# A change to a kernel

A Trainium2 kernel in raw Bass. Each change is traced through the code before it is run; then its result is given, and at the end why.

## The inputs

From the reference program:

~~~python
D_MODEL = 1024
BATCH = 1
SEQ = 256
DEPTH = 2
GRID_W = 64
CTX_LEN = 256
HEAD_DIM = 64
N_HEADS_A = 8
N_KV_A = 2
N_HEADS_B = 8
N_HEADS_C = 8
N_KV_C = 2
MIX_WIDTH = HEAD_DIM * (N_HEADS_A + N_HEADS_B + N_HEADS_C)
Q_BLOCK = 128
NB_ROWS = 8
NB_COLS = 16
WINDOW = 128
ROPE_THETA = 10000.0
EPS = 1e-6
IN_SIZES = (
    N_HEADS_A * HEAD_DIM, N_KV_A * HEAD_DIM, N_KV_A * HEAD_DIM,
    N_HEADS_B * HEAD_DIM, N_HEADS_B * HEAD_DIM, N_HEADS_B * HEAD_DIM,
    N_HEADS_C * HEAD_DIM, N_KV_C * HEAD_DIM, N_KV_C * HEAD_DIM,
    MIX_WIDTH,
)
IN_WIDTH = sum(IN_SIZES)
NSA_HEADS = 8
NSA_KV_GROUPS = 2
NSA_REP = NSA_HEADS // NSA_KV_GROUPS
CMP_LEN = 32
CMP_STRIDE = 16
CMP_HIDDEN = 128
SEL_BLOCK = 64
SEL_TOPK = 16
WINDOW_2 = 512
MOBA_HEADS = 8
MOBA_BLOCK = 256
MOBA_TOPK = 3
D_FF = 2816
NEG = -1e30
TINY = 1e-30
FORCE_BONUS = 1e4
NSA_WIDTH = NSA_HEADS * HEAD_DIM
NSA_KV_WIDTH = NSA_KV_GROUPS * HEAD_DIM
MOBA_WIDTH = MOBA_HEADS * HEAD_DIM
def setup_inputs(seed=0):
    out = dict(first_inputs(seed))
    for name, value in second_inputs(seed + 1).items():
        if name != "x":
            out[name + "_2"] = value
    return out
def setup_inputs(seed=0):
    import zlib
    import numpy as np
    out = dict(_drawn_inputs(seed))
    spreads = {}
    factors = {'q_norm_a': 8.0,
     'k_norm_a': 8.0,
     'rpb_b': 8.0,
     'sink_c': 8.0,
     'ffn1_norm_2': 8.0,
     'mix_norm_2': 8.0,
     'cmpk_pos_2': 8.0,
     'cmpv_pos_2': 12.953,
     'ffn2_norm_2': 8.0,
     'final_norm_2': 31.999}
    for name, (base, spread) in spreads.items():
        noise = np.random.default_rng([zlib.crc32(name.encode()), seed]).standard_normal(out[name].shape)
        drawn = base * np.exp(spread * noise) if base else spread * noise
        out[name] = __import__('jax').numpy.asarray(drawn.astype(out[name].dtype))
    for name, factor in factors.items():
        out[name] = (out[name] * factor).astype(out[name].dtype)
    return out
~~~

## The kernel

This version passes the check below. Parts that the changes do not touch are left out, as marked.

~~~python
from contextlib import ExitStack
from dataclasses import asdict, dataclass
import numpy as np
import concourse.bass as bass
from concourse import mybir
F32 = mybir.dt.float32
F32R = mybir.dt.float32r
ACT = mybir.ActivationFunctionType
ALU = mybir.AluOpType
AX = mybir.AxisListType
P = 128
D = 1024
# ... lines 13 to 65 left out
def block1_stages(l):
    ctx = l == 0
    nq = 4 if ctx else 2
# ... lines 69 to 76 left out
    def turn(m):
        return Stage("turn" + m, l, turns=0 if m == "B" else nq + 2)
# ... lines 79 to 84 left out
            qkv("A"), gate("A"), turn("A"), attn("A"),
            qkv("B"), wout("A"), gate("B"), turn("B"), attn("B"),
            qkv("C"), wout("B"), gate("C"), turn("C"), attn("C"), wout("C")]
def block2_stages():
    down = Stage("down1", 0, panels=DOWN_PANELS, steps=4, ticks=DOWN_PANELS + 3)
    return [Stage("up1", 0, panels=FT, steps=FT, ticks=FT), down,
            Stage("norm2", 0, norms=1, xtiles=8),
            Stage("cmp_kv", 0, panels=1, steps=1, ticks=1, turns=2),
            Stage("nsa_g", 0, panels=1, steps=1, ticks=1), Stage("nsa_q", 0, panels=2, steps=1, ticks=2, tiles=1),
            Stage("nsa_kv", 0, panels=4, steps=4, ticks=4, tiles=1),
            Stage("moba_qkv", 0, panels=6, steps=3, ticks=6, tiles=3),
            Stage("turn_nsa", 0, turns=4), Stage("cmp_attn", 0, cmps=1),
            Stage("turn_moba", 0, turns=4),
            Stage("attn", 0, panels=2 * D // PW, ticks=2 * D // PW, units=24, groups=12, pairs=8),
            Stage("merge", 0, panels=D // PW, steps=D // PW, ticks=D // PW, merges=4),
            Stage("out", 0, panels=4, steps=4, ticks=4),
            Stage("norm3", 0, norms=1, xtiles=8), Stage("up2", 0, panels=FT, steps=FT, ticks=FT),
            Stage("down2", 0, panels=DOWN_PANELS, steps=4, ticks=DOWN_PANELS + 3),
            Stage("next_norm", 0, norms=1, xtiles=8)]
def plan():
    one = {}
    at = dict.fromkeys(COUNTED, 0)
    for l in range(LAYERS):
        for s in block1_stages(l):
            s.at = dict(at)
            one[s.name, l] = s
            uses = asdict(s)
            for c in COUNTED:
                at[c] += uses[c]
    at["norms"] += 1
    two = {}
    start = dict(at)
    for s in block2_stages():
        s.at = dict(at)
        two[s.name] = s
        uses = asdict(s)
        for c in COUNTED:
            at[c] += uses[c]
    per_layer = {c: at[c] - start[c] for c in COUNTED}
    return one, two, start, per_layer
ONE, TWO, START2, PER_LAYER = plan()
def tick_tables():
    of_panel, of_step = {}, {}
    for s in [*ONE.values(), *TWO.values()]:
        p, q, t = s.at["panels"], s.at["steps"], s.at["ticks"]
        if s.name.startswith("down"):
            ends = sorted({*DOWN_STEP_ENDS, *((i + 1) * NB for i in range(DOWN_PANELS))})
            for i in range(DOWN_PANELS):
                of_panel[p + i] = t + ends.index((i + 1) * NB) + 1
            for i, e in enumerate(DOWN_STEP_ENDS):
                of_step[q + i] = t + ends.index(e) + 1
            assert len(ends) == s.ticks
            continue
        for i in range(s.panels):
            of_panel[p + i] = t + (i + 1) * s.ticks // s.panels
        for i in range(s.steps):
            of_step[q + i] = t + -(-(i + 1) * s.ticks // s.steps)
    return of_panel, of_step
PANEL_TICK, STEP_TICK = tick_tables()
ADA_SET = {s.at["panels"] + r for s in ONE.values() if s.name.startswith(("ada", "attn")) for r in range(s.panels)}
NSA_G = TWO["nsa_g"].at["panels"]
PLAIN = {NSA_G, TWO["nsa_kv"].at["panels"] + 1, TWO["nsa_kv"].at["panels"] + 3}
UNSPLIT = ADA_SET | PLAIN
def split_index(n):
    return n - sum(a < n for a in UNSPLIT)
def raw_index(n):
    return n - sum(a < n for a in PLAIN)
RAWS = [n for n in range(START2["panels"], START2["panels"] + PER_LAYER["panels"]) if n not in PLAIN]
SPLITS = [n for n in range(START2["panels"] + PER_LAYER["panels"] + 4) if n not in UNSPLIT]
def qkv_places(mixer, j):
    if mixer == "B":
        return [((Q1, K1, V1)[j // 2], (j % 2) * PW, 0, PW)]
    return [(Q1, j * PW, 0, PW)] if j < 2 else [(K1, 0, 0, P), (V1, 0, P, P)]
def bcast(ap, axis, n):
    dims = [list(d) for d in ap.ap]
    return bass.AP(ap.tensor, ap.offset, dims[:axis] + [[0, n]] + dims[axis:])
ROPED2 = 2 * LAYERS
def turn_slots(m, nq):
    if m == "B":
        slots = [[], [], [], []]
# ... lines 165 to 172 stand in the diff
ENTRY = LAYERS
RESTS = 3
DVE_START2, DVE_LAYER = 191, 77
POOL_ENTRY = 7
PANELS = START2["panels"] + LAYERS * PER_LAYER["panels"]
SPARE = 2
assert START2["panels"] % 2 == 0 and PER_LAYER["panels"] % 2 == 0
assert START2["steps"] % 2 == 0 and PER_LAYER["steps"] % 2 == 0
CONST = {}
_at = 0
for _name, _n in (("ones", P), ("sel", 2), ("eps", 1), ("ident", P),
                  ("cos1", TT * HD), ("sin1", TT * HALF), ("nsin1", TT * HALF),
                  ("cos2", TT * HALF), ("sin2", TT * HALF), ("nsin2", TT * HALF),
                  ("cosc", HALF), ("sinc", HALF), ("nsinc", HALF),
                  ("cmp_add", TT * NCMP), ("cmp_keep", TT * NCMP), ("head_of", NH), ("fold", 32), ("mask", 448), ("window", 5 * P)):
    CONST[_name] = (_at, _at + _n)
    _at += _n
NCONST = _at
NKEPT, NMASK = CONST["mask"][0], CONST["mask"][1] - CONST["mask"][0]
BIASES = 2 * 512
NFIRST = CONST["eps"][1]
SMALL1 = {"norm_w": (0, 8), "ada_b": (8, 32), "qn": (32, 96), "kn": (96, 160), "sink": (160, 168)}
NSMALL1 = 168
SMALL2 = {"n1": (0, 8), "n2": (8, 16), "n3": (16, 24), "pos": (24, 56), "w2k": (56, 120), "w2v": (120, 184),
          "n1_next": (184, 192)}
NSMALL2 = 192
NSMALLG = 16 + 2 * KT
Q1, K1, V1 = 0, 2048, 4096
Q2, KC2, KS2, VS2, M2 = 0, 1024, 1536, 2048, 2560
PT0 = 0
def program(nc, ctx, xin, smallg, small1, small2, consts, rpb, weights, out):
    def sb(name, cols, dt=F32):
        return ctx.enter_context(nc.sbuf_tensor(name, [P, cols], dt))
    def sem(name):
        return ctx.enter_context(nc.semaphore(name))
    raw = sb("raw_panels", 2 * PAN)
    whi = sb("panels_hi", 2 * PAN, F32R)
    wlo = sb("panels_lo", 2 * PAN, F32R)
    xT = sb("xT", KT * 2 * T)
    NACT = 2048 + FT * T
    acts = sb("acts", 2 * NACT, F32R)
    ahi, alo = acts[:, 0:NACT], acts[:, NACT:2 * NACT]
    tok = sb("token_major", 3 * 2048)
    work = sb("work", 2560)
    qT = sb("qT_split", 2 * 2048, F32R)
    kT = sb("kT_split", 2 * 2048, F32R)
    gates = sb("gates", 2048)
    bias = sb("near_bias", BIASES + 5 * P)
    cst = sb("consts_sb", NKEPT)
    sm1 = sb("small1_sb", LAYERS * NSMALL1)
    sm2all = sb("small2_layers", LAYERS * NSMALL2)
    sm2 = sb("small2_sb", NSMALL2)
    smg = sb("smallg_sb", NSMALLG)
    mod = sb("modulation", LAYERS * 48)
    moda = sb("modulation_scale", LAYERS * 16)
    rs = sb("token_scale", T)
    rcol = sb("token_scale_columns", 2)
    warm = sb("table_scratch", 1)
    stats = sb("softmax_stats", 8 * 8)
    maskr = sb("masks_rounded", NMASK, F32R)
    hstat = sb("head_stats", 40)
    gT = sb("branch_gates", 48)
    cmpw = sb("cmp_work", 256)
    csil = sb("silu_c", KT * 32)
    cstat = sb("cmp_stats", 16)
    pcT = gates[:, 1280:1280 + T]
    vblk = gates[:, 1536:1536 + 4 * P]
    kcp = sb("cmp_keys", 2 * 4 * NCMP, F32R)
    glu = sb("cmp_hidden", 32 + P)
    kct = sb("cmp_keys_tok", 2 * P)
    psum = ctx.enter_context(nc.psum_tensor("bank", [P, 8 * 512], F32))
    banks = [psum[:, i * 512:(i + 1) * 512] for i in range(8)]
    def const(name, rows=slice(0, P)):
        a, b = CONST[name]
        return cst[rows, a:b]
    ident, ones, eps = const("ident"), const("ones"), const("eps")
    loaded = [sem(f"panel_loaded{i}") for i in range(2)]
    hi_ready, lo_ready = sem("panel_hi_ready"), sem("panel_lo_ready")
    tick, tile_done = sem("pe_panel_or_step_done"), sem("token_tile_projected")
    freed = sem("projection_banks_freed")
# ... lines 253 to 694 left out
    def _(act):
# ... lines 696 to 707 left out
        def round_panel(n):
            round_half(n, 0)
            round_half(n, 1)
# ... lines 711 to 721 left out
        def modulate_first(k, n):
# ... lines 723 to 738 left out
            round_panel(n + 1)
# ... lines 740 to 782 left out
        def attention(blk, mixer, with_ctx, st):
            steps, pairs = attention_plan(blk, mixer, with_ctx)
            g0, p0 = st.at["groups"], st.at["pairs"]
            late = late_gate(mixer, st.layer) if blk == 1 else 0
# ... lines 787 to 845 left out
        for l in range(LAYERS):
            wctx = l == 0
            nq = 4 if wctx else 2
# ... lines 849 to 859 left out
            for m in MIX1:
                def qkv(m):
                    st = ONE["qkv" + m, l]
                    s, tiles = st.at["steps"] - 1, st.at["tiles"]
                    for j in range(st.panels):
                        n = st.at["panels"] + j
                        if j in pairs_of(m):
                            round_panel(n + 2)
                            continue
                        s += 1
                        if j - 1 in pairs_of(m):
# ... lines 871 to 873 left out
                            if m == "B" and j < 4:
# ... lines 875 to 882 left out
                                round_panel(n + 2)
# ... lines 884 to 891 left out
                            round_panel(n + 2)
# ... lines 893 to 896 left out
                        if m == "A" and j < 2:
                            round_panel(n + 2)
# ... lines 899 to 912 left out
                        if m == "C":
                            round_panel(n + 2)
# ... lines 915 to 926 left out
                def wout(m):
                    st = ONE["wout" + m, l]
                    for q in range(4):
# ... lines 930 to 948 left out
                        if q % 2:
                            n = st.at["panels"] + q // 2 + 2
                            round_panel(n)
# ... lines 952 to 956 left out
                def gate(m):
                    st = ONE["gate" + m, l]
                    b = ONE["turn" + m, l].at["turns"]
                    slots = turn_slots(m, nq)
                    for j in range(2):
                        n, s = st.at["panels"] + j, st.at["steps"] + j
                        for kind, tt in slots[2 * j] + slots[2 * j + 1] * j:
# ... lines 964 to 967 left out
                        for c in range(1 if j and late_gate(m, l) else 2):
# ... lines 969 to 971 left out
                        for kind, tt in slots[1] if j == 0 else ():
                            turns_hi(b, *((q_turned(0, tt), HD ** -0.5) if kind == "q" else (k_turned(0, m, tt),)))
                            b += 1
                        if j == 0:
                            round_panel(n + 2)
# ... lines 977 to 988 left out
        for layer in range(LAYERS):
# ... lines 990 to 1040 left out
            q0, kv0, m0 = (TWO[x].at["panels"] for x in ("nsa_q", "nsa_kv", "moba_qkv"))
            round_panel(q0)
# ... lines 1043 to 1052 left out
            act.activation(gate_rows, step_banks(s)[0], ACT.Copy).then_inc(freed, 1)
            round_panel(q0 + 1)
            def tokens(name, c):
                st = TWO[name]
                s, n = st.at["steps"] + c, st.at["panels"] + 2 * c + (2 if name == "nsa_kv" else 1)
                if name == "nsa_kv":
                    act.wait_ge(freed, now(freed, s + 2))
                else:
                    act.wait_ge(freed, now(freed, s))
                for tt in range(TT):
                    act.wait_ge(*((tick, now(tick, PANEL_TICK[n])) if tt else (tile_done, now(tile_done, st.at["tiles"] + c + 1))))
                    bank, scale = step_banks(s)[tt], rcol[:, tt:tt + 1]
                    if name == "nsa_q":
                        e = act.activation(tok[:, Q2 + tt * 512:Q2 + (tt + 1) * 512], bank[:, :], ACT.Identity, scale=scale)
                    elif name == "nsa_kv":
                        dst = tok[:, KS2:KS2 + 1024].rearrange("p (c t w) -> p c t w", c=2, t=2)[:, :, tt, :]
                        e = act.activation(dst.rearrange("p c (j w) -> p c j w", j=2),
                                           bank[:, :].rearrange("p (j c w) -> p c j w", j=2, c=2), ACT.Identity, scale=scale)
                    else:
                        a = M2 + tt * 1536 + c * 512
                        e = act.activation(tok[:, a:a + 512], bank[:, :], ACT.Identity, scale=scale)
                e.then_inc(freed, 1)
            def compress_out(j):
                s = TWO["nsa_kv"].at["steps"] + 2 * j + 1
                begin(s)
                act.activation(compress_rows(j), step_banks(s)[0][:, 0:P], ACT.Copy).then_inc(freed, 1)
            def compress_gelu(j):
                act.wait_ge(folded, now(folded, j + 2))
                dst, src = glu[:, 0:32], step_banks(TWO["nsa_kv"].at["steps"] + 2 * j + 1)[1][:, 0:32]
                if j == 1:
                    dst = glu[:, 32:32 + P].rearrange("p (g r c) -> p g r c", g=2, r=4)
                    src = bcast(src.rearrange("p (g c) -> p g c", g=2), 2, 4)
                act.activation(dst, src, ACT.Gelu_apprx_tanh).then_inc(fold_out, 1)
            round_panel(kv0)
            b = st.at["turns"]
            x2 = gates[:, 0:4 * 272].rearrange("p (k t) -> p k t", k=4)
            for tt in range(TT):
                src = tile4(turn_bank(b)[:, :], 4)
                o = 1 - tt
                turns(b, (x2[0:HD, :, tt * P:(tt + 1) * P], src[0:HD]),
                      (x2[HD:P, :, tt * P - tt:tt * P + P - 1], src[HD:P, :, o:P]))
                b += 1
            act.wait_ge(folded, now(folded, 1))
            for tt in range(TT):
                e = act.activation(gT[:, tt * 24:(tt + 1) * 24], step_banks(TWO["nsa_g"].at["steps"])[1][:, tt * 24:(tt + 1) * 24],
                                   ACT.Sigmoid, scale=rcol[:, tt:tt + 1])
            e.then_inc(fold_out, 1)
            tokens("nsa_q", 0)
            round_panel(kv0 + 2)
            begin(TWO["nsa_kv"].at["steps"])
            act.sem_inc(freed, 1)
            compress_out(0)
            round_panel(m0)
            tokens("nsa_kv", 0)
            compress_out(1)
            compress_gelu(0)
            b = TWO["turn_nsa"].at["turns"]
            round_panel(m0 + 1)
            act.wait_ge(cm_pe, now(cm_pe, 1))
            act.activation(kct[0:32, 0:HD], banks[7][0:32, 0:HD], ACT.Copy).then_inc(cm_act, 1)
            compress_gelu(1)
            round_panel(m0 + 2)
            for tt in range(TT):
                turns_hi(b, q_turned(0, tt), HD ** -0.5)
                b += 1
            tokens("moba_qkv", 0)
            round_panel(m0 + 3)
            for tt in range(TT):
                turns_hi(b, k_turned(0, "nsa", tt))
                b += 1
            act.wait_ge(cm_pe, now(cm_pe, 2))
            act.activation(cmp_keys_part(0, 0), cmp_keys_from(0), ACT.Copy)
            act.activation(cmp_keys_part(0, 1), cmp_keys_from(1), ACT.Copy).then_inc(cm_act, 1)
            round_panel(m0 + 4)
            tokens("moba_qkv", 1)
            round_panel(m0 + 5)
            act.wait_ge(cm_dve, now(cm_dve, 3))
            act.activation(cmpw[:, :], cmpw[:, :], ACT.Exp).then_inc(cm_act, 1)
            b = TWO["turn_moba"].at["turns"]
            for tt in range(TT):
# ... lines 1133 to 1141 stand in the diff
            st = TWO["merge"]
            for j in range(4):
                act.wait_ge(merge_scaled, now(merge_scaled, 2 * j + 2))
                for c in range(2):
                    g = merge_gate_place(2 * j + c)
                    act.activation(g, g, ACT.Sigmoid).then_inc(merge_gate, 1)
                round_half(st.at["panels"] + j + 2, 0)
                act.wait_ge(merged, now(merged, st.at["merges"] + j + 1))
                act.activation(ahi[:, H2 + 2048 + j * 512:H2 + 2048 + (j + 1) * 512],
                               work[:, (j % 2) * 1024 + 512:(j % 2) * 1024 + 1024], ACT.Copy).then_inc(mhi_ready, 1)
                round_half(st.at["panels"] + j + 2, 1)
            st = TWO["out"]
            for j in range(4):
                if j < RESTS:
                    residual_rest(st.at["steps"] + j, 1.0)
                round_half(st.at["panels"] + j + 2, 0)
                act.wait_ge(freed, now(freed, st.at["steps"] + j + 1))
                norm_hi(small("n3"), (2 * j, 2 * j + 1))
                round_half(st.at["panels"] + j + 2, 1)
            norm_root(TWO["norm3"].at["norms"])
            up(TWO["up2"], FT)
            down(TWO["down2"], small("n1_next"))
            k = TWO["next_norm"].at["norms"]
            if layer < LAYERS - 1:
                norm_root(k)
            else:
                act.wait_ge(suma_done, now(suma_done, k))
                root(cstat[:, 8:12], banks[7][:, 0:4])
            Place.layer = None
    @block.vector
    def _(dve):
        chain = Chain(dve_chain)
        Place.layer = Place.turn = None
        def split_half(n, h):
            if n in UNSPLIT:
                return
            dve.wait_ge(hi_ready, now(hi_ready, 2 * split_index(n) + h + 1))
            a, b = h * PAN // 2, (h + 1) * PAN // 2
            dve.tensor_tensor(slot_lo(n, a, b), raw_of(n, a, b),
                              slot_hi(n, a, b).bitcast(F32), ALU.subtract).then_inc(lo_ready, 1)
        def split_panel(n):
            split_half(n, 0)
            split_half(n, 1)
        def begin(s):
            dve.wait_ge(tick, now(tick, STEP_TICK[s]))
            dve.wait_ge(freed, now(freed, s))
        def inverse(dst, k):
            dve.wait_ge(std_ready, now(std_ready, k))
            return dve.reciprocal(dst, dst)
        def second_norm(k):
            st = ONE["wout" + MIX1[-1], 0]
            n = st.at["panels"] + 3
            def normed(kt):
                half = x_normed(kt)[:, 0:T]
                dve.tensor_tensor(half, half, banks[7][:, 0:T], ALU.mult).then_inc(tile_ready, 1)
            def latents_lo(kt):
                dve.wait_ge(xhi_ready, 8 * k + kt + 1)
                i = 48 + kt * 2
                dve.scalar_tensor_tensor(act_x(alo, 1, kt, 0, T), x_normed(kt)[:, 0:T], mod[:, i:i + 1],
                                         act_x(ahi, 1, kt, 0, T).bitcast(F32), ALU.add, ALU.subtract).then_inc(x_split, 1)
            scaled_c(2, 0, 3)
            scaled_c(3, 0, 4)
            inverse(cstat[:, 0:4], 3).then_inc(inv_cols, 1)
            dve.wait_ge(xl_ready, KT)
            dve.wait_ge(scale_rows, 1)
            normed(0)
            normed(1)
            latents_lo(0)
            normed(2)
            latents_lo(1)
            begin(st.at["steps"] + 3)
            residual_c(3, 1).then_inc(freed, 1)
            latents_lo(2)
            normed(4)
            latents_lo(3)
            normed(6)
            latents_lo(4)
            scaled_c(2, 1, st.at["steps"] + 3)
            scaled_c(3, 1, st.at["steps"] + 4)
            inverse(cstat[:, 4:8], 4).then_inc(inv_cols, 1)
# ... lines 1222 to 1308 left out
        def attention(blk, mixer, with_ctx, st):
            steps, pairs = attention_plan(blk, mixer, with_ctx)
            g0, p0 = st.at["groups"], st.at["pairs"]
            late = late_gate(mixer, st.layer) if blk == 1 else 0
# ... lines 1313 to 1316 left out
            for i in range(len(steps) + 6):
                j = i - 4
                if 0 <= j < len(steps) and steps[j].last:
# ... lines 1320 to 1327 left out
                    elif blk == 1:
# ... lines 1329 to 1469 left out
        for l in range(LAYERS):
# ... lines 1471 to 1488 left out
            def head_norm(j, split=None):
# ... lines 1490 to 1492 left out
                if split is not None and not wctx:
                    split_half(split, 0)
# ... lines 1495 to 1500 left out
                if split is not None:
                    split_half(split, 0 if wctx else 1)
# ... lines 1503 to 1511 left out
                if split is not None and wctx:
                    split_half(split, 1)
# ... lines 1514 to 1535 left out
            def rotate(j):
                if j == 2:
                    rope_tiles(K1, 0, 2, dup=True)
                elif j is not None:
# ... lines 1540 to 1583 left out
            def gate(m):
                b = ONE["turn" + m, l].at["turns"]
                slots = turn_slots(m, nt)
                for j in range(2):
                    for kind, tt in slots[2 * j] + slots[2 * j + 1]:
# ... lines 1589 to 1594 left out
                    if j == 0 and late_gate(m, l):
                        split_panel(n)
                    if j == 1 and not late_gate(m, l):
# ... lines 1598 to 1658 left out
        for layer in range(LAYERS):
# ... lines 1660 to 1725 left out
            def rotate(tt, what):
# ... lines 1727 to 1730 left out
                elif what == "nsa_k":
# ... lines 1732 to 1737 left out
            q0, kv0, m0 = (TWO[x].at["panels"] for x in ("nsa_q", "nsa_kv", "moba_qkv"))
# ... lines 1739 to 1761 left out
            split_panel(m0)
# ... lines 1763 to 1766 left out
            split_panel(m0 + 1)
# ... lines 1768 to 1771 left out
            split_panel(m0 + 2)
            for tt in range(TT):
                turns_lo(b + tt, b + tt - 2, q_turned(0, tt), q_turned(1, tt), HD ** -0.5)
            split_panel(m0 + 3)
# ... lines 1776 to 1784 left out
            split_panel(m0 + 4)
# ... lines 1786 to 1794 left out
            split_panel(m0 + 5)
# ... lines 1796 to 1820 left out
            split_panel(m0 + 6)
# ... lines 1822 to 1866 left out
    def _(pe):
# ... lines 1868 to 1896 left out
        def feature_major_rest(n, bank, m, rhs, inputs=None, blocks=range(NB)):
# ... lines 1898 to 1954 left out
        def warming(n, bank=banks[5], source=work[:, 2048:2560]):
# ... lines 1956 to 1969 left out
        def token_sums(bank, squares, ready, steps, done=None):
# ... lines 1971 to 1999 left out
        def attention(blk, mixer, with_ctx, st, ahead):
            steps, pairs = attention_plan(blk, mixer, with_ctx)
            g0, p0 = st.at["groups"], st.at["pairs"]
            late = late_gate(mixer, st.layer) if blk == 1 else 0
# ... lines 2004 to 2096 left out
        for l in range(LAYERS):
# ... lines 2098 to 2120 left out
                            warming(2 if j == 2 else 3, banks[2])
                        ada_panel(j, banks[5 + j % 2])
                    if t:
                        pe.wait_ge(pair_ready, t)
                    for j in (2 * t, 2 * t + 1):
                        pe.wait_ge(freed, st.at["steps"] + j + 1)
                        r, c = ROWS0 + (j % 2) * PW, 4 * (t + 4 * (j % 2))
                        o = to_columns(tok[:, r:r + PW], banks[4][:, c:c + 4])
                    o.then_inc(pair_cols, 1)
                    if t:
                        first_products(2 * t - 2)
                        first_products(2 * t - 1)
                first_products(KT - 2)
                first_products(KT - 1).then_inc(tick, 1)
            else:
                over_rows_of_tokens(banks[5], 0)
                warming(2, banks[4], squares_a(0))
            def qkv(m):
                st = ONE["qkv" + m, l]
                s = st.at["steps"] - 1
                for j in range(st.panels):
                    n = st.at["panels"] + j
                    if j in pairs_of(m):
                        tiles = token_tiles(m, j, wctx)
                        pair = [step_banks(s + 1 + tt // 2)[tt % 2] for tt in range(tiles)]
                        near = near_tiles(j, wctx)[1:3] if m == "B" and j < 4 else None
                        token_half(n, 0, pair, 1, s + 1, done=(0, 1) if j == 0 else (), near=near)
                        token_half(n + 1, 1, pair, 1, s + 1, near=near)
                        s += tiles // 2
                        continue
                    if j - 1 in pairs_of(m):
                        continue
                    s += 1
                    if m == "A" and j == 0 and wctx:
                        continue
                    take(s)
                    full = qkv_places(m, j)[0][0] != Q1 or wctx
                    dst = [step_banks(s)[tt // 2][:, (tt % 2) * PW:(tt % 2 + 1) * PW] for tt in range(4 if full else 2)]
                    if m == "A" and j == 0:
                        for kt in range(KT):
                            if kt == 3:
                                token_sums(banks[4], squares_b, (accb_ready, sqb_ready), (0, 3), sumb_done)
                            if kt == 5:
                                pe.wait_ge(inva_ready, 1)
                                over_rows_of_tokens(banks[5], 1)
                            need(n, kt // 4)
                            pe.wait_ge(x_split, 8 * k + kt + 1)
                            wh, wl = wblock(n, kt)
                            for tt, d in enumerate(dst):
                                xh, xl = (act_x(x, 1, kt, tt * P, (tt + 1) * P) for x in (ahi, alo))
                                o = mm3(d, xh, xl, wh, wl, kt == 0 and tt % 2 == 0, kt == KT - 1)
                    else:
                        for tt, d in enumerate(dst):
                            if m == "A" and j == 2 and tt == 2 and not wctx:
                                pe.wait_ge(ctx_split, KT)
                            o = token_major(n, d, 1, tt)
                    o.then_inc(tick, 1)
            def qkv_ahead(m, k):
                st = ONE["qkv" + m, l]
                s = st.at["steps"]
                tiles = {0: (0,), 1: (1,)}.get(k, ()) if m == "B" or not wctx else {1: (0, 1)}.get(k, ())
                for tt in tiles:
                    if tt == 0:
                        take(s)
                    if m == "B":
                        feature_quarter(st.at["panels"], 0, 0, step_banks(s)[tt], tt, *near_tiles(0, wctx)[1:3])
                        continue
                    token_quarter(st.at["panels"], 0, 0, step_banks(s)[tt], tt, 1)
            def turn_tile(m, kind, tt, b):
                if kind == "q":
                    a = Q1 + tt * 512
                    turn(b, [tok[:, a + i * P:a + (i + 1) * P] for i in range(4)])
                else:
                    turn(b, [work[:, 1024 + t * 256 + g * P:1024 + t * 256 + (g + 1) * P]
                             for g in range(2) for t in (2 * tt, 2 * tt + 1)])
            def gate(m):
                st = ONE["gate" + m, l]
                b = ONE["turn" + m, l].at["turns"]
                slots = turn_slots(m, nt)
                for j in range(2):
# ... lines 2201 to 2207 stand in the diff
                        if c == 1 or j and late_gate(m, l) and not split:
                            o.then_inc(tick, 1)
                        if m == "A" and wctx and j + c == 0:
                            pe.wait_ge(pads_zero, 1)
                            pe.wait_ge(consts_in, 32)
                        if slots[2 * j + c] and b == ONE["turn" + m, l].at["turns"]:
                            if m != "B":
                                pe.wait_ge(q_roped, 2 * l + (1 if m == "A" else 2))
                            pe.wait_ge(freed, now(freed, ONE["qkv" + m, l].at["steps"] + ONE["qkv" + m, l].steps))
                            if ONE["attn" + m, l].at["pairs"] >= 1:
                                pe.wait_ge(omul, now(omul, ONE["attn" + m, l].at["pairs"]))
                        for kind, tt in slots[2 * j + c]:
                            if kind == "k" and m != "B":
                                pe.wait_ge(roped, 2 * l + (1 if m == "A" else 2))
                            turn_tile(m, kind, tt, b)
                            b += 1
                        if split:
                            feature_major(n, step_banks(s)[c][:, 0:w], c,
                                          lambda b: (act_x(ahi, 1, b, 0, w), act_x(alo, 1, b, 0, w)),
                                          range(4, NB), begins=False).then_inc(tick, 1)
            def wout_product(m, j, c, e, kt):
                st = ONE["wout" + m, l]
                n, s = st.at["panels"] + j, st.at["steps"] + 2 * j + c
                a = kt * 512 + (2 * c + e) * P
                need(n, (a + P - 1) // (PAN // 2))
                ux = [x[:, U1 + kt * 512:U1 + kt * 512 + w] for x in (ahi, alo)]
                return mm3(step_banks(s)[e][:, 0:w], slot_hi(n, a, a + P), slot_lo(n, a, a + P), *ux, kt == 0, kt == 3)
            def wout_tile(kt, halves, done=()):
                st, at = ONE["woutC", l], ONE["attnC", l]
                for c in halves:
                    if c in done:
                        continue
                    if kt == 0:
                        take(st.at["steps"] + c)
                    pe.wait_ge(usplit, at.at["pairs"] + (NPAIR if wctx else 0) + kt + 1)
                    for e in range(2):
                        o = wout_product("C", 0, c, e, kt)
                    if kt == 3:
                        o.then_inc(tick, 1)
            def wout_ahead(k):
                if k == 0 and not wctx:
                    wout_tile(0, (0,))
                if k == 1 and not wctx:
                    wout_tile(1, (0,))
                    wout_tile(0, (1,))
                    wout_tile(1, (1,))
                if k == 1 and wctx:
                    wout_tile(0, (0, 1))
            def wout(m):
                st = ONE["wout" + m, l]
                at = ONE["attn" + m, l]
                if m != "C":
                    pe.wait_ge(usplit, at.at["pairs"] + at.pairs)
                if m == "C":
                    for kt in range(4):
                        wout_tile(kt, range(2), () if kt > 1 or kt and wctx else range(2))
                for j in range(2):
                    n = st.at["panels"] + j
                    for c in range(2):
                        if m == "C" and j == 0:
                            continue
                        s = st.at["steps"] + 2 * j + c
                        take(s)
                        if m == "C" and wctx and j + c == 2:
                            pe.wait_ge(mod_ready, 2)
                            for part in range(2):
                                for e in range(2):
                                    for kt in range(4):
                                        a = kt * 512 + (2 + e) * P
                                        need(n, (a + P - 1) // (PAN // 2))
                                        ux = [x[:, U1 + kt * 512 + part * T:U1 + kt * 512 + (part + 1) * T] for x in (ahi, alo)]
                                        o = mm3(step_banks(s)[part][:, e * T:(e + 1) * T], slot_hi(n, a, a + P), slot_lo(n, a, a + P),
                                                *ux, kt == 0 and e == 0, kt == 3)
                                        if (part, e, kt) == (0, 1, 0):
                                            token_sums(banks[6], squares_a, (acca_ready, sqa_ready), (0,))
                                        if (part, e, kt) == (1, 0, 1):
                                            token_sums(banks[6], squares_a, (acca_ready, sqa_ready), (2,))
                                        if (part, e, kt) == (1, 0, 3):
                                            token_sums(banks[6], squares_a, (acca_ready, sqa_ready), (3,), suma_done)
                                        if (part, e, kt) == (1, 1, 2):
                                            over_rows_of_tokens(banks[7], 0)
                                if part == 0:
                                    o.then_inc(last_latents, 1)
                            o.then_inc(tick, 1)
# ... lines 2292 to 2522 left out
def weight_stream(a):
# ... lines 2524 to 2537 left out
    for l in range(LAYERS):
        w_in, w_out = a["w_in"][l], a["w_out"][l]
        gate0 = w_in.shape[1] - 3 * hb
        def qkv(m):
            for j in range(QKV_PANELS[m]):
# ... lines 2543 to 2545 left out
                elif j - 1 not in pairs_of(m):
# ... lines 2547 to 2686 left out
    both = np.concatenate([a["x"][0].T.reshape(KT, P, T), a["ctx"][0].T.reshape(KT, P, T)], 2)
# ... lines 2688 to 2698 left out
~~~

## The check

Each version is built for the chip and then run in the instruction-level simulator with its race detector on. The run must end, and the outputs must be finite and agree with the reference within bounds. A version can fail by a data race, a semaphore race, a deadlock, NaN or inf, wrong values, a read of memory that it has not written, or a refusal by the build. The simulator fills memory that was never written with NaN and refuses most reads of bytes that still belong to an earlier tile. The race detector takes semaphore waits and drains, with what follows from them, as order. Queue order serves between TensorE's matmuls and transposes, except in the row-tile case below; on another engine it does not order a compute instruction's write after an earlier compute instruction's read, whatever the distance. It also counts as data races, when nothing orders them, two engines on one PSUM bank and 32-partition quadrant, reads included; two matmuls from different row tiles of one tiling mode into one bank and quadrant; and two Pool instructions in which different Q7 cores both read or both write the same 16 partitions, the cores being counted from each operand's start partition. A wait on an engine's compute instruction covers its earlier compute instructions. Most reads of SBUF or PSUM bytes last written under another tensor's name are refused, padding included.

## Change 1, to the kernel above

~~~diff
--- before.py
+++ after.py
@@ -165,8 +165,10 @@
     elif m == "C":
         slots = [[("q", 2), ("q", 3)], [("k", 0), ("k", 1)], [("q", 0), ("q", 1)], []]
         slots = slots if nq == 4 else [slots[2], slots[1], [], []]
+    elif nq == 4:
+        slots = [[], [("q", 0), ("q", 1)], [("k", 0), ("k", 1), ("q", 2), ("q", 3)], []]
     else:
-        slots = [[], [("q", 0), ("q", 1)], [("k", 0), ("k", 1), ("q", 2), ("q", 3)], []]
+        slots = [[], [("q", 0), ("q", 1)], [], [("k", 0), ("k", 1)]]
     return [[x for x in slot if x[0] == "k" or x[1] < nq] for slot in slots]
 def late_gate(m, l):
     return 0 if (m, l) == ("A", 1) else 3 * l + "ABC".index(m) + 1 - l
@@ -1133,9 +1135,9 @@
                 turns_hi(b + tt, q_turned(0, TT + tt), HD ** -0.5)
             round_panel(m0 + 6)
             tokens("moba_qkv", 2)
-            round_panel(m0 + 7)
             act.wait_ge(cm_pe, now(cm_pe, 5))
             act.activation(pcT, banks[7][:, 0:T], ACT.Copy).then_inc(cm_act, 1)
+            round_panel(m0 + 7)
             for tt in range(TT):
                 turns_hi(b + TT + tt, k_turned(0, "moba", tt))
             attention(2, None, False, TWO["attn"])
@@ -2201,7 +2203,7 @@
                     n, s = st.at["panels"] + j, st.at["steps"] + j
                     take(s)
                     for c in range(1 if j and late_gate(m, l) else 2):
-                        split = j == 1 and wctx
+                        split = j == 1 and (wctx or m == "A" and c == 1)
                         o = feature_major(n, step_banks(s)[c][:, 0:w], c,
                                           lambda b: (act_x(ahi, 1, b, 0, w), act_x(alo, 1, b, 0, w)),
                                           range(4 if split else NB), ends=not split)
~~~

### Trace

1. The diff, hunk by hunk.
 - `turn_slots`: for m == "A" with nq == 2 the list changes from `[[], [q0,q1], [k0,k1,(q2,q3 filtered)], []]` to `[[], [q0,q1], [], [k0,k1]]`. It touches the order of turn entries in slots 2 and 3, read by PE, Act and DVE.
 - Act, block 2: `round_panel(m0 + 7)` moves from before to after the `cm_pe` wait and the `pcT` copy (bank 7 to `gates`, `cm_act` increment).
 - PE `gate`: `split` is now also true for m == "A", j == 1, c == 1 without wctx. It touches the step banks of step s, `tick`, and the turn banks.

2. Which mixers reach the changed list? "B" and "C" have their own branches, so only "A". With nq == 4 the list is the old one. With nq == 2 (l == 1) the flattened order is q0, q1, k0, k1, as before after filtering. The turn number b of each tile is unchanged, and `turns = nq + 2 = 4` matches.

3. Act's `gate` loops `for kind, tt in slots[2 * j] + slots[2 * j + 1] * j`. For j = 0 that is slots[0], empty; then `for kind, tt in slots[1] if j == 0` takes q0, q1. For j = 1 it is slots[2] + slots[3]*1 = k0, k1, the same list as before. DVE iterates `slots[2 * j] + slots[2 * j + 1]`: j = 0 gives q0, q1; j = 1 gives k0, k1. Both are unchanged in sequence.

4. PE, l = 1, m = "A". `late_gate("A", 1)` is 0, so the c range is 2 for both j. j = 0: split False; c = 0 has no slot; c = 1 increments tick and then turns q0, q1. j = 1, c = 0: split = (False or (True and False)) = False; full feature_major, no tick as c != 1; slots[2] is empty. j = 1, c = 1: split True; `range(4)` with `ends=False`, then `if c == 1 or ...` is true and increments tick.

5. Does that give a double tick? The condition reads `c == 1 or j and late_gate(m, l) and not split`. Python binds `and` tighter, so at c = 1 the first increment fires on the half product whatever split is. After k0 and k1, `if split:` runs `feature_major(..., range(4, NB), begins=False).then_inc(tick, 1)`. Hence two increments for j = 1.

6. Did the passing code ever do that? With wctx, l = 0: `late_gate("A", 0)` = 0 + 0 + 1 - 0 = 1, "B" 2, "C" 3, all nonzero. So at j = 1 the range is 1, c is only 0, split is True, and `not split` suppresses the first tick; the second feature_major supplies the single one. For l = 1 the old split was False. The double path is new.

7. What is expected? The plan's gate stage line is left out, but the old code ticks once per j at l = 1, "A": total 2 for the stage. `tick_tables` derives PANEL_TICK and STEP_TICK from `ticks`, which the diff does not alter. The new count is 3. From here every `tick` value PE reaches is one higher than the tables hold.

8. First consumer: gate A j = 1's step. Act's `now(tick, STEP_TICK[s])` is met by the first increment, which fires on the c = 1 half product. So a reader of the step's bank for c = 1 may start while PE still has turns k0, k1 and the blocks 4..NB to add to the same bank. PE waits in between: `pe.wait_ge(roped, 2 * l + 1)` before each k turn, which lengthens the window. The bank read by another engine then meets PE writes to the same bank and quadrants with nothing ordering them. The Trainium skill's PSUM page says that such a pair is a collision, the hardware not arbitrating; the check counts it as a data race.

9. Could the reader be held by something else? Act's gate for j = 1 first handles k0 and k1, whose lines at 964 to 967 are left out; if they wait on the turn results, Act starts after the k turns are done, though the second feature_major follows those turns and is still pending. Nothing printed orders its end before the read: the sole signal is the second tick, which the table does not ask for.

10. Later steps also see tick early by one: a panel slot may be rounded while PE reads the last product. Could it hang instead? Waits are `ge`, so a surplus increment frees waiters; `now` is unseen. An incomplete sum would also give wrong values.

11. The Act move: `pcT` copy needs `cm_pe` 5, which PE may raise only after work that needs panel m0 + 7. PE's block-2 lines are left out. The move shifts only Act's order, and pcT's operands are the same. Unresolved, and later in the run than layer 1 of block 1.

12. Forecast: the surplus tick of step 5 is certain at l = 1, mixer A, and comes first. It releases readers of an unfinished PSUM bank, and slot writers under a running matmul. A data race on that bank is the likely first report, with wrong values the next most likely.

Verdict before the run: it fails with a data race (chance of passing: 4 in 100).

### Result

The version failed with a data race.

~~~text
PsumBankConflict: PSUM bank conflict (core 0): Activation READ(bank) and the earlier PE WRITE(bank) both use PSUM bank 1, partitions 0-31, and nothing orders them: the earlier instruction is PE instruction #2854 and engine Activation is only synchronized with PE instructions through #2842.
Prior Instruction I-10454 :  PE Matmult out=[dt.float32@bank_set+512:[[4096, 128], [1, 256]]] in=[dt.float32r@acts_set+3584:[[15360, 128], [1, 256]], dt.float32r@panels_lo_set+1920:[[4096, 128], [1, 128]]] start_tensor_calc=False stop_tensor_calc=True tile_size=(128, 128) tile_position=(0, 0)  update:S[pe_panel_or_step_done]++1
Current Instruction I-1594 : ACT Activation out=[dt.float32@gates_set+1536:[[2048, 128], [1, 256]]] in=[dt.float32@bank_set+512:[[4096, 128], [1, 256]], 0, 1, 0] func=ActivationFunctionType.Silu  update:S[projection_banks_freed]++1
~~~

## Trying a fix

Step 5 found it: the first tick fires on the half product. Act's Silu I-1594 reads PSUM bank 1, ordered through PE #2842 only; PE #2854 (I-10454), block 7 of the second half, comes twelve later. The repair must make `not split` govern both alternatives, leaving one tick.

~~~diff
--- before.py
+++ after.py
@@ -2208,5 +2208,5 @@
                                           lambda b: (act_x(ahi, 1, b, 0, w), act_x(alo, 1, b, 0, w)),
                                           range(4 if split else NB), ends=not split)
-                        if c == 1 or j and late_gate(m, l) and not split:
+                        if not split and (c == 1 or j and late_gate(m, l)):
                             o.then_inc(tick, 1)
                         if m == "A" and wctx and j + c == 0:
~~~

With `not split` outside the parentheses, mixer A of layer 1 ticks for j == 1 only after blocks 4 to NB, so its count returns to two; every other mixer and layer keeps its ticks. The k turns still precede that tick, as before the change, so no new cycle is likely. What remains is the moved `round_panel(m0 + 7)`: PE's block-2 lines are left out, and the first fault could have hidden a race or deadlock there. Chance of passing: 84 in 100.

The patched version passed the check.

The run confirms that the single tick after the whole sum orders Act's read, and no second fault showed; the patched version was not run on a chip. The patch cures the fault without extra order and keeps the split product, the new slots and the moved `round_panel(m0 + 7)`. It gives up only the early signal on the half sum. No run tested that move or the new slots alone.

## Why change 1 failed

The order comes from the code: in `A or B and not C` the last term guards only B, and a completion increment vouches for nothing issued after it. Before the change, a split occurred only at c = 0 of layer 0, where `not split` did apply, and layer 1 never split, so its tick at c = 1 followed the whole sum. The conflict rule comes from the check. A chip would be harmed: the read can take an incomplete sum, and the Trainium skill's PSUM page says same-bank, same-quadrant overlap raises `PSUM_COLLISION` with wrong data for readers.

The trace in hindsight. The forecast was right. Steps 5, 6 and 8 decided it and hold on the precedence, the new path and the consumer. Step 8 draws the window too wide: by the instruction count Act was probably held until the k turns were done, as step 9 allowed, so only the blocks of `range(4, NB)` lay open and the `roped` waits did not lengthen the window. Step 9 rested on left-out Act lines; the result bears out its conclusion that nothing orders the end of the second half before the read. Step 7 took the expected tick total from the old code, because the gate stage line is not printed, and step 10 built on that total. Step 11's doubt about `round_panel(m0 + 7)` is settled for the check by the patched version, which keeps that move and passes.

To carry over. When a condition that splits an accumulation in two is widened to a new case, evaluate the completion increment with real operator precedence for that case, and check that the increment its readers wait for comes after the last product they need, with no surplus one before it.
